# A change to a kernel

A Trainium2 kernel in Tile. Each change is traced through the code before it is run; then its result is given, and at the end why.

## The inputs

From the reference program:

~~~python
D_MODEL = 1024
BATCH = 1
SEQ = 1024
DEPTH = 2
DEC_BATCH = 8
DEC_SEQ = 1
PAST_LEN = 8192
PAGE_SIZE = 128
A_WIDTH = D_MODEL * 3 // 8
A_DK = 64
A_DV = 64
A_HEADS = A_WIDTH // A_DK
B_WIDTH = D_MODEL * 3 // 8
B_DV = 64
B_HEADS = B_WIDTH // B_DV
B_DK = B_DV // 2
B_QK = B_HEADS * B_DK
GLA_RANK = 16
GLA_TAU = 16.0
C_WIDTH = D_MODEL - A_WIDTH - B_WIDTH
C_GROUP = 16
C_GROUPS = C_WIDTH // C_GROUP
C_STATE = 64
MIX_WIDTH = A_WIDTH + B_WIDTH + C_WIDTH
CHUNK = 64
NORM_EPS = 1e-6
IN_SIZES = (A_WIDTH, A_WIDTH, A_WIDTH, A_WIDTH, B_QK, B_QK, B_WIDTH, B_WIDTH, GLA_RANK, C_WIDTH, C_WIDTH)
IN_TOTAL = sum(IN_SIZES)
kernel_name = 'hymba_style_hgrn2_gla_s5_step'
_first_inputs = setup_inputs
_narrow_inputs = setup_inputs
~~~

The reference program's inputs, by name, type and shape:

~~~text
x_prompt: float32 [1, 1024, 1024]
x_sample: float32 [8, 1, 1024]
state_hgrn: float32 [2, 8, 6, 64, 64]
state_gla: float32 [2, 8, 6, 32, 64]
state_s5_re: float32 [2, 8, 16, 64]
state_s5_im: float32 [2, 8, 16, 64]
norm_g: float32 [2, 1024]
w_in: float32 [2, 1024, 3216]
hg_lb_logits: float32 [2, 384]
hg_norm_g: float32 [2, 384]
gla_w2: float32 [2, 16, 192]
gla_b2: float32 [2, 192]
gla_norm_g: float32 [2, 384]
s5_A_re: float32 [2, 16, 64]
s5_A_im: float32 [2, 16, 64]
s5_B_re: float32 [2, 16, 64, 16]
s5_B_im: float32 [2, 16, 64, 16]
s5_C_re: float32 [2, 16, 16, 64]
s5_C_im: float32 [2, 16, 16, 64]
s5_D: float32 [2, 256]
s5_log_dt: float32 [2, 16]
s5_w_glu: float32 [2, 256, 256]
s5_b_glu: float32 [2, 256]
w_out: float32 [2, 1024, 1024]
final_norm_g: float32 [1024]
~~~

## The kernel

This version passes the check below. Parts that the changes do not touch are left out, as marked.

~~~python
import math
from contextlib import ExitStack, contextmanager
import concourse.bass as bass
import concourse.tile as tile
from concourse import mybir
from concourse._compat import with_exitstack
F32 = mybir.dt.float32
F32R = mybir.dt.float32r
I8 = mybir.dt.int8
AF = mybir.ActivationFunctionType
ALU = mybir.AluOpType
P = 128
NL = 2
T = 1024
ND = 8
NT = T + ND
KD = 8
BLK = [(0, 384), (384, 384), (768, 264)]
EPS = 1e-6
LASTU = 2
RANGE = 42.0
FLOOR = -44.0
PI = 3.14159265358979
MAGIC = 12582912.0
C1, C2, C3 = 6.28125, 0.0019350051879882812, 3.019915981956753e-07
V_NG, V_HG, V_GG, V_B2, V_BG, V_LR, V_LI, V_DT, V_FG, V_LB, V_N = 0, 8, 11, 14, 16, 18, 26, 34, 42, 50, 56
NSLOT = 16
PU, PT, PV, PX, PY, PG = 1, 4, 0, 0, 1, 1
SCALE = [(range(8), ((0, 4), (4, 8))), ((0, 1, 2, 3, 4), ((5, 8), (0, 2), (2, 5))), ((0, 1), ((2, 5), (5, 8), (0, 2)))]
@with_exitstack
def tile_hybrid_step(ctx: ExitStack, tc: tile.TileContext, a: dict, nl=NL, limit=RANGE):
    nc = tc.nc
    V, S, G, TE, SY = nc.vector, nc.scalar, nc.gpsimd, nc.tensor, nc.sync
    cst = ctx.enter_context(tc.tile_pool(name="cst", bufs=1))
    lay = ctx.enter_context(tc.tile_pool(name="lay", bufs=1))
    big = ctx.enter_context(tc.tile_pool(name="big", bufs=1))
    slots = ctx.enter_context(tc.tile_pool(name="slots", bufs=1))
    wp = ctx.enter_context(tc.tile_pool(name="wp", bufs=1))
    tp = ctx.enter_context(tc.tile_pool(name="tp", bufs=1))
    ps = ctx.enter_context(tc.tile_pool(name="ps", bufs=1, space=bass.MemoryType.PSUM))
    dram = ctx.enter_context(tc.tile_pool(name="dram", bufs=1, space=bass.MemoryType.DRAM))
    free = [f"s{i}" for i in range(NSLOT)]
    LARGE = free[:6]
    owner = {}
    cnt = [0]
    def nm(s):
        cnt[0] += 1
        return f"{s}_{cnt[0]}"
    def alloc(name, shape, dt=F32):
        assert free, f"no slot for {name}: " + str(sorted(owner.values()))
        large = math.prod(shape[1:]) > NT
        t = next((t for t in free if (t in LARGE) == large or not wide[0]), None) or next(t for t in free if not large)
        free.remove(t)
        owner[t] = name
        x = slots.tile(shape, dt, tag=t, name=nm(name), padded_shape=None)
        tag_of[id(x)] = t
        keep.append(x)
        return x
    tag_of = {}
    keep = []
    wide = [False]
    def release(x):
        t = tag_of.pop(id(x))
        del owner[t]
        free.append(t)
    def psum(tag, shape=(P, 512), dt=F32):
        n = {"g": 2, "att": 1, "o": 2, "aux": 2}[tag]
        return ps.tile(list(shape), dt, tag=tag, bufs=n, name=nm("ps_" + tag))
    def tmp(tag, shape, dt=F32, bufs=1):
        return tp.tile(list(shape), dt, tag=tag, bufs=bufs, name=nm(tag))
    threads = []
    def tick():
        for th in list(threads):
            try:
                next(th)
            except StopIteration:
                threads.remove(th)
    def spawn(gen):
        threads.append(gen)
        return gen
    def need(n, large=0):
        while len(free) < n + large or sum(t in LARGE for t in free) < large:
            yield
    def room(n=1):
        for _ in range(4000):
            if len(free) >= n:
                return
            tick()
        raise AssertionError("slots: " + str(sorted(owner.values())))
    def pause(n):
        for _ in range(n):
            yield
    class Lock:
        def __init__(self):
            self.held = False
        def take(self):
            while self.held:
                yield
            self.held = True
        def give(self):
            self.held = False
    core_lock, dec_lock = Lock(), Lock()
    decodes = [0]
    def drain_decode(n):
        while decodes[0] < n:
            tick()
    def drain(th):
        while th in threads:
            tick()
    def act(out, in_, func, **kw):
        return S.activation(out=out, in_=in_, func=func, **kw)
    @contextmanager
    def foreign():
        with tc.manual_schedule(engines={mybir.EngineType.Activation}):
            yield
            S.preload_act_table_set("natural_log_exp_and_others")
    def mm(out, lhsT, rhs, start=True, stop=True):
        TE.matmul(out=out, lhsT=lhsT, rhs=rhs, start=start, stop=stop)
    ident = cst.tile([P, P], F32, name="ident")
    maskA = cst.tile([P, 64], I8, name="maskA")
    maskB = cst.tile([P, P], I8, name="maskB")
    maskD = cst.tile([P, P], I8, name="maskD")
    ones = cst.tile([P, P], F32, name="ones")
    V.memset(ones, 1.0)
    obd = cst.tile([P, P], F32R, name="obd")
# ... lines 126 to 129 left out
    zero = cst.tile([P, 1], F32, name="zero")
    V.memset(zero, 0.0)
    epsc = cst.tile([P, 1], F32, name="epsc")
    V.memset(epsc, EPS)
    atts = [cst.tile([P, 2, 2, P], F32, name=f"atts{i}") for i in range(2)]
    hh = big.tile([P, KD, NT], F32R, name="hh")
    def blocks(dt):
        return [big.tile([P, KD, n], dt, tag=f"lo{b}", name=nm("lo")) for b, (o, n) in enumerate(BLK)]
    lo = []
    x1d = dram.tile([P, KD, NT], F32, name="x1d")
    lv = {}
    def load_layer(l):
        vec = lay.tile([P, V_N], F32, tag="vec", bufs=2, name=nm("vec"))
        SY.dma_start(out=vec, in_=a["vec"][l])
        lv["vec"] = vec
    rn = big.tile([P, NT], F32, name="rn")
    def rstd(pr, b):
        o, n = BLK[b]
        r = rn[:, o:o + n]
        t = tmp("sl", [P, 512], F32R).bitcast(F32)[:, :n]
        act(out=r, in_=pr, func=AF.Ln, scale=1.0 / 1024.0, bias=epsc)
        act(out=r, in_=r, func=AF.Exp, scale=-0.5)
        V.tensor_tensor(out=t, in0=r, in1=r, op=ALU.mult)
        V.scalar_tensor_tensor(out=t, in0=pr, scalar=1024.0 * EPS, in1=t, op0=ALU.add, op1=ALU.mult)
        V.tensor_scalar(out=t, in0=t, scalar1=-0.5 / 1024.0, scalar2=1.5, op0=ALU.mult, op1=ALU.add)
        V.tensor_tensor(out=r, in0=r, in1=t, op=ALU.mult)
    def parts(x, k, b, vec):
        o, n = BLK[b]
        g = vec[:, V_NG + k:V_NG + k + 1]
        act(out=hh[:, k, o:o + n], in_=x, func=AF.Copy, scale=g)
        V.scalar_tensor_tensor(out=lo[b][:, k, :], in0=x, scalar=g, in1=hh[:, k, o:o + n].bitcast(F32),
                               op0=ALU.mult, op1=ALU.subtract)
# ... lines 162 to 190 left out
    class WStream:
        def __init__(self):
            self.q = []
            self.ready = {}
            self.loaded = 0
            self.split = 0
            self.raw = {}
        def push(self, src, dest=None):
            self.q.append((src, dest))
            return len(self.q) - 1
        def load(self, upto):
            while self.loaded <= min(upto, 2 * len(self.q) - 1):
                i, h = divmod(self.loaded, 2)
                r = wp.tile([P, 4, P], F32, tag="raw", bufs=2, name=nm("raw"))
                SY.dma_start(out=r, in_=self.q[i][0][:, 4 * h:4 * h + 4, :])
                self.raw[self.loaded] = r
                self.loaded += 1
        def do_split(self, upto, eng=None):
            while self.split <= min(upto, 4 * len(self.q) - 1):
# ... lines 210 to 214 left out
                if dest is None:
                    wh = wp.tile([P, 2, P], F32R, tag="wh", bufs=6, name=nm("wh"))
                    wl = wp.tile([P, 2, P], F32R, tag="wl", bufs=6, name=nm("wl"))
# ... lines 218 to 226 left out
        def get(self, i, k):
            self.do_split(4 * i + k // 2)
            wh, wl = self.ready[4 * i + k // 2]
            return wh[:, k % 2, :], wl[:, k % 2, :]
    W = WStream()
    def gemm_tile(i, blocks, rhs, evac, last=True, ks=range(KD), banks="ggg"):
        for b in blocks:
            o, n = BLK[b]
# ... lines 235 to 249 left out
    def hrhs(k, b):
        o, n = BLK[b]
        return hh[:, k, o:o + n], lo[b][:, k, :]
    flags = cst.tile([P, 32], F32, name="flags")
    V.memset(flags, 0.0)
    fin = cst.tile([P, 2], F32, name="fin")
    ok = cst.tile([1, 1], mybir.dt.int32, name="ok")
    fcol = [0]
    def flag_min(x2d, scale):
        c = fcol[0]
        fcol[0] += 1
        p0 = x2d.shape[0]
        V.tensor_reduce(out=flags[:p0, c:c + 1], in_=x2d, axis=mybir.AxisListType.X, op=ALU.min)
        if scale != 1.0:
            V.tensor_scalar(out=flags[:p0, c:c + 1], in0=flags[:p0, c:c + 1], scalar1=scale, scalar2=None, op0=ALU.mult)
    def softplus_neg(out, x, scale=1.0):
        act(out=out, in_=x, func=AF.Ln, scale=scale, bias=ones[:x.shape[0], 0:1])
    def sigmoid(out, z):
        act(out=out, in_=z, func=AF.Exp, scale=-1.0)
        softplus_neg(out, out)
        act(out=out, in_=out, func=AF.Exp, scale=-1.0)
    def cmul(e, dr, di, ar, ai, br, bi, t):
        e.tensor_tensor(out=dr, in0=ar, in1=br, op=ALU.mult)
        e.tensor_tensor(out=t, in0=ai, in1=bi, op=ALU.mult)
        e.tensor_tensor(out=dr, in0=dr, in1=t, op=ALU.subtract)
        e.tensor_tensor(out=di, in0=ar, in1=bi, op=ALU.mult)
        e.tensor_tensor(out=t, in0=ai, in1=br, op=ALU.mult)
        e.tensor_tensor(out=di, in0=di, in1=t, op=ALU.add)
    def series(i):
        return (-1.0) ** (i // 2) / math.factorial(i)
    def s5_prep(l, d):
        vec = lv["vec"]
        s5w = lay.tile([P, 4, 8, 16], F32, tag="s5w", name=nm("s5w"))
        SY.dma_start(out=s5w, in_=a["s5w"][l])
        sm = lay.tile([P, 16, 8], F32, tag="sm", name=nm("sm"))
        x0 = lay.tile([P, 2, 8, 8], F32, tag="x0", name=nm("x0"))
        SY.dma_start(out=x0, in_=a["x0"][l])
        pw = lay.tile([P, 2, 9, 8], F32, tag="pw", name=nm("pw"))
        pv = lay.tile([P, 2, 7, 8], F32, tag="pv", name=nm("pv"))
        bb = lay.tile([P, 2, 8, 16], F32, tag="bb", name=nm("bb"))
        cbd = lay.tile([P, 2, 4, 32], F32, tag="cbd", name=nm("cbd"))
        G.memset(cbd, 0.0)
        so = lay.tile([P, 2, 8, 8], F32, tag="so", name=nm("so"))
        lr, li, ldt = (vec[:, c:c + 8] for c in (V_LR, V_LI, V_DT))
        dt, ld, th, mag, m8, n, r, sn, cs, t1, t2, rd, cr, ci = (sm[:, i] for i in range(14))
        act(out=dt, in_=ldt, func=AF.Exp)
        V.tensor_tensor(out=ld, in0=lr, in1=dt, op=ALU.mult)
        V.tensor_tensor(out=th, in0=li, in1=dt, op=ALU.mult)
        act(out=mag, in_=ld, func=AF.Exp)
        act(out=m8, in_=ld, func=AF.Exp, scale=8.0)
        V.tensor_scalar(out=n, in0=th, scalar1=1.0 / (2 * PI), scalar2=MAGIC, op0=ALU.mult, op1=ALU.add)
        V.tensor_scalar(out=n, in0=n, scalar1=MAGIC, scalar2=None, op0=ALU.subtract)
        V.scalar_tensor_tensor(out=r, in0=n, scalar=-C1, in1=th, op0=ALU.mult, op1=ALU.add)
        V.scalar_tensor_tensor(out=r, in0=n, scalar=-C2, in1=r, op0=ALU.mult, op1=ALU.add)
        V.scalar_tensor_tensor(out=r, in0=n, scalar=-C3, in1=r, op0=ALU.mult, op1=ALU.add)
        V.tensor_scalar(out=r, in0=r, scalar1=3.1415925, scalar2=-3.1415925, op0=ALU.min, op1=ALU.max)
        yield
        V.tensor_scalar(out=r, in0=r, scalar1=0.25, scalar2=None, op0=ALU.mult)
        V.tensor_tensor(out=n, in0=r, in1=r, op=ALU.mult)
# ... lines 309 to 312 left out
        V.scalar_tensor_tensor(out=sn, in0=sn, scalar=1.0, in1=r, op0=ALU.add, op1=ALU.mult)
        V.tensor_scalar(out=cs, in0=cs, scalar1=1.0, scalar2=None, op0=ALU.add)
        for _ in range(2):
# ... lines 316 to 320 left out
        V.tensor_tensor(out=ar, in0=mag, in1=cs, op=ALU.mult)
        V.tensor_tensor(out=ai, in0=mag, in1=sn, op=ALU.mult)
        V.tensor_tensor(out=t1, in0=lr, in1=lr, op=ALU.mult)
        V.tensor_tensor(out=t2, in0=li, in1=li, op=ALU.mult)
        V.tensor_tensor(out=t1, in0=t1, in1=t2, op=ALU.add)
        V.reciprocal(out=rd, in_=t1)
        V.tensor_scalar(out=n, in0=ar, scalar1=-1.0, scalar2=None, op0=ALU.add)
        V.tensor_tensor(out=t1, in0=n, in1=lr, op=ALU.mult)
        V.tensor_tensor(out=t2, in0=ai, in1=li, op=ALU.mult)
        V.tensor_tensor(out=t1, in0=t1, in1=t2, op=ALU.add)
        V.tensor_tensor(out=cr, in0=t1, in1=rd, op=ALU.mult)
        V.tensor_tensor(out=t1, in0=ai, in1=lr, op=ALU.mult)
        V.tensor_tensor(out=t2, in0=n, in1=li, op=ALU.mult)
        V.tensor_tensor(out=t1, in0=t1, in1=t2, op=ALU.subtract)
        V.tensor_tensor(out=ci, in0=t1, in1=rd, op=ALU.mult)
# ... lines 336 to 348 left out
        def unit(ur, ui):
            V.tensor_tensor(out=t1, in0=ur, in1=ur, op=ALU.mult)
            V.tensor_tensor(out=t2, in0=ui, in1=ui, op=ALU.mult)
            V.tensor_tensor(out=t1, in0=t1, in1=t2, op=ALU.add)
            V.tensor_scalar(out=t1, in0=t1, scalar1=-0.5, scalar2=1.5, op0=ALU.mult, op1=ALU.add)
            V.tensor_tensor(out=ur, in0=ur, in1=t1, op=ALU.mult)
            V.tensor_tensor(out=ui, in0=ui, in1=t1, op=ALU.mult)
# ... lines 356 to 370 left out
    def s5_thread(l, dd, usd, udd, ud, st, s5w, x0, pw, pv, bb, cbd, so, m8):
        sp = lay.tile([P, 2, 8], F32, tag="sp", name=nm("sp"))
        sd = lay.tile([P, 2, 4, 8], F32, tag="sd", name=nm("sd"))
        t512 = tmp("t512", [P, 512])
        st["yk"] = []
        for hf in range(2):
# ... lines 377 to 380 left out
            U = alloc("s5U", [P, 8, 136])
# ... lines 382 to 387 left out
            E_ = alloc("s5E", [P, 2, 4, P])
# ... lines 389 to 399 left out
            PB = alloc("s5PB", [P, 2, 4, P])
# ... lines 401 to 467 left out
            W_ = alloc("s5W", [P, 2, 4, P])
# ... lines 469 to 498 left out
            O_ = alloc("s5O", [P, 2, 4, P])
# ... lines 500 to 528 left out
            ysd = dram.tile([8, 16, 8, P], F32, name=nm("ysd"))
            ydd = dram.tile([P, 8], F32, name=nm("ydd"))
# ... lines 531 to 547 left out
    def prep(l):
        s5["d"] = {}
        s5["th"] = spawn(s5_prep(l, s5["d"]))
    def layer(l, slow=False):
# ... lines 552 to 563 left out
        w2 = lay.tile([96, 192], F32R, tag="w2", name=nm("w2"))
        act(out=w2, in_=w2r, func=AF.Copy)
        V.tensor_tensor(out=w2[64:96], in0=w2r[64:96], in1=w2[64:96].bitcast(F32), op=ALU.subtract)
        dd = lay.tile([16, 16], F32, tag="dd", name=nm("dd"))
        SY.dma_start(out=dd, in_=a["dd"][l])
        UC0, VB0, QB0, KB0, QK1, VA0, F0, Q0, ZC0, ZB0, ZA0 = 0, 2, 5, 6, 7, 8, 11, 12, 20, 17, 22
        usd = dram.tile([2, P, 8, P], F32, name=nm("usd"))
        udd = dram.tile([2, P, 8], F32, name=nm("udd"))
        vdd = dram.tile([8, 768], F32, name=nm("vdd"))
# ... lines 573 to 580 left out
        V.tensor_copy(out=wr[:, :, :, 0:16], in_=w3)
        V.tensor_tensor(out=wr[:, :, :, 16:32], in0=w3, in1=wr[:, :, :, 0:16].bitcast(F32), op=ALU.subtract)
        ucp = [alloc("ucp", [P, 8, P]) for _ in range(2)]
        ud = tmp("ud", [P, 2, 8])
        def ev_uc(i):
            def ev(b, p):
                o, n = BLK[b]
                m = min(n, T - o)
                ks = lambda x: x.rearrange("p (k s) -> p k s", s=8)
                V.tensor_tensor(out=ucp[i].rearrange("p s k -> p k s")[:, o // 8:(o + m) // 8, :],
                                in0=ks(p[:, :m]), in1=ks(rn[:, o:o + m]), op=ALU.mult)
                if m < n:
                    V.tensor_tensor(out=ud[:, i], in0=p[:, m:n], in1=rn[:, T:NT], op=ALU.mult)
            return ev
# ... lines 595 to 613 left out
        def start(gen):
            spawn(gen)
            while slow and threads:
                tick()
            return gen
        def ev_copy(dst):
            def f(b, p):
                o, n = BLK[b]
                V.tensor_tensor(out=dst[:, o:o + n], in0=p, in1=rn[:, o:o + n], op=ALU.mult)
            return f
# ... lines 624 to 666 left out
        def chain(*gens):
            for g in gens:
                yield from g
# ... lines 670 to 704 left out
        def values(w0, part):
            vt = big.tile([P, 3 * NT], F32, tag=f"vx{part}", name=nm("v"))[:, :3072].rearrange("p (c f) -> p c f", f=384)
            for i in range(3):
                room(1)
                f = alloc("vf", [P, NT])
                gemm_tile(wt[w0 + i], [0, 1, 2], hrhs, ev_copy(f))
                spawn(turn(vt, f, part, i))
            return vt
        def turn(vt, f, part, i):
            for h in range(2):
                p = psum("aux")
                for c in range(4):
                    t0 = (4 * h + c) * P
                    TE.transpose(out=p[:, c * P:(c + 1) * P], in_=f[:, t0:t0 + P], identity=ident)
                act(out=vt[:, 4 * h:4 * h + 4, i * P:(i + 1) * P], in_=p.rearrange("p (c f) -> p c f", f=P),
                    func=AF.Copy)
                yield
            p = psum("aux")
            TE.transpose(out=p[:8, :P], in_=f[:, T:NT], identity=ident)
            vd = tmp("vd", [8, P])
            act(out=vd, in_=p[:8, :P], func=AF.Copy)
# ... lines 726 to 728 left out
        odec = lay.tile([P, 6, 8], F32, tag="odec", name=nm("odec"))
        def decay(g, x, pr, ch, sc, plus=None):
            nch = T // ch
            for c in range(nch):
                cs = slice(c * ch, (c + 1) * ch)
                V.tensor_tensor_scan(out=g[:, cs], data0=zero[:pr].to_broadcast([pr, ch]) if plus is None else plus[:, cs],
                                     data1=x[:, cs], initial=0.0, op0=ALU.add, op1=ALU.subtract)
            yield
# ... lines 737 to 742 left out
            flag_min(bm[:, :nch], sc)
            V.tensor_tensor(out=g3, in0=g3, in1=bm[:, :nch].unsqueeze(2).to_broadcast([pr, nch, ch]), op=ALU.subtract)
            V.tensor_scalar(out=g[:, :T], in0=g[:, :T], scalar1=-RANGE / sc, scalar2=RANGE / sc, op0=ALU.max, op1=ALU.min)
            yield
            act(out=ac[:, :nch], in_=ac[:, :nch], func=AF.Exp, scale=sc)
            return ac
        def factors(s, ac, n):
            x = s[:, :64 * n].rearrange("p (v c) -> p v c", c=n)
            G.tensor_copy(out=x, in_=ac[:, :n].unsqueeze(1).to_broadcast([s.shape[0], 64, n]))
            G.memset(x[:, :, 0:1], 0.0)
        def states(s, kv, n):
            V.tensor_tensor_scan(out=s[:, :64 * n], data0=s[:, :64 * n], data1=kv[:, :64 * n], initial=0.0,
                                 op0=ALU.mult, op1=ALU.add)
        def headnorm(po, half, dst):
            sq = tmp("sq", [P, 512])
            sh = tmp("sh", [P, 512], F32R)
            sl = tmp("sl", [P, 512], F32R)
            act(out=sq, in_=po, func=AF.Square)
            act(out=sh, in_=sq, func=AF.Copy)
            V.tensor_tensor(out=sl, in0=sq, in1=sh.bitcast(F32), op=ALU.subtract)
            yield
            pn = psum("aux")
            mm(pn, obd, sh, start=True, stop=False)
            mm(pn, obd, sl, start=False, stop=True)
            rs = tmp("sq", [P, 512])
            act(out=rs, in_=pn, func=AF.Ln, scale=1.0 / 64.0, bias=epsc)
            act(out=rs, in_=rs, func=AF.Exp, scale=-0.5)
            V.tensor_tensor(out=dst[:, 512 * half:512 * half + 512], in0=po, in1=rs, op=ALU.mult)
        def decode(pr, nh, kd, f8, k8, q8, head0, u0, sin, sout):
            yield from dec_lock.take()
            qbd = tmp("qbd", [P, 8, 32])[:pr]
            G.memset(qbd, 0.0)
            for h in range(nh):
                V.tensor_copy(out=qbd[h * kd:(h + 1) * kd, :, h], in_=q8[h * kd:(h + 1) * kd, :])
            sbs = []
            for b0 in (0, 4):
                sb = tmp("dS", [P, 4, 64], bufs=2)[:pr]
                vb = tmp("dV", [P, 4, 64])[:pr]
                SY.dma_start(out=sb, in_=sin[:, b0:b0 + 4, :])
                for h in range(nh):
                    SY.dma_start(out=vb[h * kd:(h + 1) * kd], in_=vdd[b0:b0 + 4, (head0 + h) * 64:(head0 + h) * 64 + 64]
                                 .unsqueeze(0).to_broadcast([kd, 4, 64]))
                yield
                G.tensor_tensor(out=sb, in0=sb, in1=f8[:, b0:b0 + 4].unsqueeze(2).to_broadcast([pr, 4, 64]), op=ALU.mult)
                G.tensor_tensor(out=vb, in0=vb, in1=k8[:, b0:b0 + 4].unsqueeze(2).to_broadcast([pr, 4, 64]), op=ALU.mult)
                G.tensor_tensor(out=sb, in0=sb, in1=vb, op=ALU.add)
                yield
                SY.dma_start(out=sout[:, b0:b0 + 4, :], in_=sb)
                sbs.append(sb)
            yield
            po = psum("aux")
            for i, sb in enumerate(sbs):
                for b in range(4):
                    mm(po[32 * b:32 * b + 32, 64 * i:64 * i + 64], qbd[:, 4 * i + b, :], sb[:, b, :])
            stg = tmp("dV", [P, 4, 64]).rearrange("p a b -> p (a b)")[:, :P]
            act(out=stg, in_=po[:, :P], func=AF.Copy)
            po = psum("aux")
            TE.transpose(out=po[:, :P], in_=stg, identity=ident)
            stg = tmp("dO", [P, 4, 4])[:, :nh]
            act(out=stg, in_=po[:, :P].rearrange("p (b h) -> p h b", h=32)[:, :nh], func=AF.Copy)
            for h in range(nh):
                u, hf = divmod(h, 2)
                for i in range(2):
                    SY.dma_start(out=odec[64 * hf:64 * hf + 64, u0 + u, 4 * i:4 * i + 4], in_=stg[64 * i:64 * i + 64, h, :])
            dec_lock.give()
            decodes[0] += 1
        def inputs_a(s1, s2, qs, x):
            with foreign():
                act(out=s2, in_=s1, func=AF.Sigmoid, scale=-1.0)
                act(out=s1, in_=s1, func=AF.Sigmoid)
                act(out=x, in_=qs, func=AF.Sigmoid)
            V.tensor_tensor(out=qs, in0=qs, in1=x, op=ALU.mult)
        def unit_a(j, s1, s2, qs):
# ... lines 816 to 829 left out
            q8 = tmp("q8", [P, 8], bufs=6)
            d = slice(T, NT)
            act(out=k8, in_=s1[:, d], func=AF.Exp, scale=-1.0)
            if l == 0:
# ... lines 834 to 854 left out
            yield
            kt, qt = s2, qs
            yield from core_lock.take()
            yield from need(1)
            ktm = alloc("ktm", [P, 8, P])
            for h in range(2):
                p = psum("aux")
                for i in range(4):
                    t0 = 512 * h + P * i
                    TE.transpose(out=p[:, i * P:(i + 1) * P], in_=kt[:, t0:t0 + P], identity=ident)
                act(out=ktm[:, 4 * h:4 * h + 4, :].rearrange("p a b -> p (a b)"), in_=p, func=AF.Copy)
                yield
            Sp = tmp("Sp", [P, 1024])
            factors(Sp, ac, 16)
            S3 = Sp.rearrange("p (v c) -> p c v", c=16)
            yield from need(1)
            on = alloc("onorm", [P, NT])
            po = None
            asb = {}
            def kv():
                p = [psum("aux").rearrange("p (c v) -> p c v", v=64) for _ in range(2)]
                for c in range(16):
                    pr_, par = divmod(c, 2)
                    for h in range(2):
                        mm(p[par][64 * h:64 * h + 64, pr_, :], ktm[64 * par:64 * par + 64, pr_, 64 * h:64 * h + 64],
                           vA[64 * par:64 * par + 64, pr_, (2 * j + h) * 64:(2 * j + h) * 64 + 64])
                x = on[:, :T].rearrange("p (v k r) -> p r k v", k=8, r=2)
                for par in range(2):
                    V.tensor_tensor(out=x[:, par], in0=p[par], in1=ac.rearrange("p (k r) -> p r k", r=2)[:, par]
                                    .unsqueeze(2).to_broadcast([P, 8, 64]), op=ALU.mult)
                states(Sp, on, 16)
            def att(qd):
                p = psum("att", (P, 2, 512))
                for pp in range(2):
                    for par in range(2):
                        t0 = (4 * qd + 2 * pp + par) * 64
                        for h in range(2):
                            mm(p[64 * par:64 * par + 64, h, pp * 64:pp * 64 + 64], kt[64 * h:64 * h + 64, t0:t0 + 64],
                               qt[64 * h:64 * h + 64, t0:t0 + 64])
                d = atts[qd % 2]
                for par in range(2):
                    r = slice(64 * par, 64 * par + 64)
                    V.copy_predicated(out=d[r, :, :, 64 * par:64 * par + 64],
                                      mask=maskA[r].unsqueeze(1).unsqueeze(1).to_broadcast([64, 2, 2, 64]),
                                      data=p[r, :, :P].rearrange("p h (a t) -> p h a t", a=2))
            def oo(qd, po):
                d = atts[qd % 2]
                for pp in range(2):
                    pair = 2 * qd + pp
                    t0 = (pair % 4) * P
                    for h in range(2):
                        ph = slice(64 * h, 64 * h + 64)
                        mm(po[ph, t0:t0 + P], vA[:, pair, (2 * j + h) * 64:(2 * j + h) * 64 + 64], d[:, h, pp, :],
                           start=True, stop=False)
                    for c in (2 * pair, 2 * pair + 1):
                        t1 = (c % 8) * 64
                        for h in range(2):
                            ph = slice(64 * h, 64 * h + 64)
                            if c:
                                mm(po[ph, t1:t1 + 64], S3[ph, c - 1, :], qt[ph, c * 64:c * 64 + 64],
                                   start=False, stop=(c % 2 == 1))
            if j == 0:
                for x in atts:
                    G.memset(x[0:64, :, :, 64:P], 0.0)
            kv()
            att(0)
            yield
            onorm[j] = on
            po = psum("o")
            oo(0, po)
            att(1)
            yield
            oo(1, po)
            yield from headnorm(po, 0, on)
            release(ktm)
            att(2)
            sfin = tmp("sfin", [P, 64], bufs=2)
            G.tensor_copy(out=sfin, in_=S3[:, 15])
            SY.dma_start(out=a["hg_p"][l, :, j], in_=sfin)
            yield
            po = psum("o")
            oo(2, po)
            att(3)
            yield
            oo(3, po)
            release(kt)
            release(qt)
            yield from headnorm(po, 1, on)
            core_lock.give()
        def unit_b(ti, s, q, k):
            nh = 4 if ti == 0 else 2
            pr = nh * 32
            h0 = 4 * ti
            f8 = tmp("f8", [P, 8], bufs=6)[:pr]
            k8 = tmp("k8", [P, 8], bufs=6)[:pr]
# ... lines 950 to 952 left out
            V.tensor_scalar(out=q8, in0=q[:pr, T:NT], scalar1=32.0 ** -0.5, scalar2=None, op0=ALU.mult)
            spawn(decode(pr, nh, 32, f8, k8, q8, 6 + h0, 3 + 2 * ti, a[f"gl_in{ti}"][l], a[f"gl_out{ti}"][l]))
            yield from need(1)
            ep = alloc("ep", [pr, T])
# ... lines 957 to 967 left out
            for h in range(2):
                p = psum("aux")
                for i in range(4):
                    t0 = 512 * h + P * i
                    TE.transpose(out=p[:, i * pr:(i + 1) * pr], in_=k[:pr, t0:t0 + P], identity=ident[:pr, :pr])
                act(out=ktm[:, 4 * h:4 * h + 4, :].rearrange("p a b -> p (a b)"), in_=p[:, :4 * pr], func=AF.Copy)
                yield
            Sp = tmp("Sp", [P, 1024])[:pr]
            factors(Sp, ac, 8)
            S3 = Sp[:, :512].rearrange("p (v c) -> p c v", c=8)
            yield from need(1)
            on = alloc("onorm", [P, NT])
            p = psum("aux").rearrange("p (c v) -> p c v", v=64)
            for c in range(8):
                for h in range(nh):
                    mm(p[32 * h:32 * h + 32, c, :], ktm[:, c, 32 * h:32 * h + 32],
                       vB[:, c, (h0 + h) * 64:(h0 + h) * 64 + 64])
            V.tensor_tensor(out=on[:pr, :512].rearrange("p (v c) -> p c v", c=8), in0=p[:pr],
                            in1=ac[:, :8].unsqueeze(2).to_broadcast([pr, 8, 64]), op=ALU.mult)
            states(Sp, on[:pr], 8)
            sfin = tmp("sfin", [P, 64], bufs=2)[:pr]
            G.tensor_copy(out=sfin, in_=S3[:, 7])
            SY.dma_start(out=a[f"gl_p{ti}"][l], in_=sfin)
            release(ktm)
            yield
            seq = [(hp, c) for hp in range(nh // 2) for c in range(4)]
            def att(i):
                hp, c2 = seq[i]
                p = psum("att", (P, 2, 512))
                for cc in range(2):
                    t0 = (2 * c2 + cc) * P
                    for g in range(2):
                        r0 = 32 * (2 * hp + g)
                        mm(p[:, g, cc * P:cc * P + P], k[r0:r0 + 32, t0:t0 + P], q[r0:r0 + 32, t0:t0 + P])
                V.copy_predicated(out=atts[i % 2], mask=maskB.unsqueeze(1).unsqueeze(1).to_broadcast([P, 2, 2, P]),
                                  data=p[:, :, :2 * P].rearrange("p h (a t) -> p h a t", a=2))
            def oo(i, po):
                hp, c2 = seq[i]
                d = atts[i % 2]
                for cc in range(2):
                    c = 2 * c2 + cc
                    t0 = (c % 4) * P
                    if c:
                        for g in range(2):
                            hd = 2 * hp + g
                            mm(po[64 * g:64 * g + 64, t0:t0 + P], S3[32 * hd:32 * hd + 32, c - 1, :],
                               q[32 * hd:32 * hd + 32, c * P:c * P + P], start=True, stop=False)
                    for g in range(2):
                        hd = 2 * hp + g
                        mm(po[64 * g:64 * g + 64, t0:t0 + P], vB[:, c, (h0 + hd) * 64:(h0 + hd) * 64 + 64],
                           d[:, g, cc, :], start=(c == 0), stop=True)
            att(0)
            yield
            po = None
            for i in range(len(seq)):
                hp, c2 = seq[i]
                if c2 % 2 == 0:
                    po = psum("o")
                if c2 == 0:
                    if hp:
                        yield from need(1)
                        on = alloc("onorm", [P, NT])
                    onorm[3 + 2 * ti + hp] = on
                if i + 1 < len(seq):
                    att(i + 1)
                oo(i, po)
                if c2 % 2:
                    if i == len(seq) - 1:
                        release(q)
                        release(k)
                    yield from headnorm(po, c2 // 2, on)
                else:
                    yield
            core_lock.give()
        def scan_pair(f, q, k, r0, kd, head, sel, u, sfin):
            r = slice(r0, r0 + 2 * kd)
            vx_, h0 = (vA, head) if u < 3 else (vB, head - 6)
            yield from need(3)
            on = alloc("onorm", [P, NT])
            onorm[u] = on
            kv, x = alloc("kv", [P, T]), alloc("xs", [P, T])
            po = [psum("o") for _ in range(2)]
            for v in range(64):
                p = psum("att", (P, 2, 512))
                for c in range(8):
                    for g in range(2):
                        e = (h0 + g) * 64 + v
                        mm(p[r0 + g * kd:r0 + (g + 1) * kd, c // 4, (c % 4) * P:(c % 4 + 1) * P],
                           vx_[:, c, e:e + 1].to_broadcast([P, kd]), ident)
                V.tensor_tensor(out=kv[r], in0=k[r, :T], in1=p[r].rearrange("p a b -> p (a b)"), op=ALU.mult)
                V.tensor_tensor_scan(out=x[r], data0=f[r, :T], data1=kv[r], initial=0.0, op0=ALU.mult, op1=ALU.add)
                V.tensor_copy(out=sfin[r, v:v + 1], in_=x[r, T - 1:T])
                V.tensor_tensor(out=x[r], in0=x[r], in1=q[r, :T], op=ALU.mult)
                for h in range(2):
                    mm(po[h], sel[r, 63 - v:191 - v], x[r, 512 * h:512 * h + 512], start=(v == 0), stop=(v == 63))
                yield
            release(kv)
            release(x)
            yield from headnorm(po[0], 0, on)
            yield from headnorm(po[1], 1, on)
        def scan_a(j, s1, s2, qs):
            f8, k8, q8 = (tmp(t, [P, 8], bufs=6) for t in ("f8", "k8", "q8"))
            yield from need(1)
            x = alloc("x", [P, NT])
            inputs_a(s1, s2, qs, x)
            release(x)
            if l:
                V.tensor_scalar(out=s1, in0=s1, scalar1=om1[:, j:j + 1], scalar2=lb1[:, j:j + 1], op0=ALU.mult, op1=ALU.add)
                V.tensor_scalar(out=s2, in0=s2, scalar1=om1[:, j:j + 1], scalar2=None, op0=ALU.mult)
            for d, x in ((f8, s1), (k8, s2), (q8, qs)):
                V.tensor_copy(out=d, in_=x[:, T:NT])
            spawn(decode(P, 2, 64, f8, k8, q8, 2 * j, j, a["hg_in"][l, :, j], a["hg_out"][l, :, j]))
            sfin = tmp("sfin", [P, 64], bufs=2)
            yield from scan_pair(s1, qs, s2, 0, 64, 2 * j, selA, j, sfin)
            SY.dma_start(out=a["hg_p"][l, :, j], in_=sfin)
            for x in (s1, s2, qs):
                release(x)
        def scan_b(ti, s, q, k):
            nh = 4 if ti == 0 else 2
            pr = nh * 32
            f8, k8, q8 = (tmp(t, [P, 8], bufs=6)[:pr] for t in ("f8", "k8", "q8"))
            yield from need(1)
# ... lines 1090 to 1097 left out
            for d, x in ((f8, s), (k8, k), (q8, q)):
                V.tensor_copy(out=d, in_=x[:pr, T:NT])
            spawn(decode(pr, nh, 32, f8, k8, q8, 6 + 4 * ti, 3 + 2 * ti, a[f"gl_in{ti}"][l], a[f"gl_out{ti}"][l]))
            sfin = tmp("sfin", [P, 64], bufs=2)[:pr]
            for hp in range(nh // 2):
                yield from scan_pair(s, q, k, 64 * hp, 32, 6 + 4 * ti + 2 * hp, selB, 3 + 2 * ti + hp, sfin)
            SY.dma_start(out=a[f"gl_p{ti}"][l], in_=sfin)
            for x in (s, q, k):
                release(x)
        if slow:
# ... lines 1108 to 1113 left out
            for r in range(4):
                c = 63 + 64 * (r % 2)
                V.memset(selB[32 * r:32 * r + 32, c:c + 1], 1.0)
        vB = values(VB0, 1)
        room(2)
        qb0, kb0 = alloc("qb0", [P, NT]), alloc("kb0", [P, NT])
# ... lines 1120 to 1130 left out
        vA = values(VA0, 0)
# ... lines 1132 to 1142 left out
        def split_space():
            if spare:
                return spare.pop()
            room()
            return alloc("m", [P, NT], F32R)
        cb = [slice(o, o + n) for o, n in BLK]
        def gate(w, u):
            room()
            z = alloc("z", [P, NT])
            gemm_tile(w, [0, 1, 2], hrhs, ev_copy(z))
            room()
            sg = alloc("sg", [P, NT])
            for b, c in enumerate(cb):
                V.tensor_scalar(out=z[:, c], in0=z[:, c], scalar1=FLOOR, scalar2=None, op0=ALU.max)
                sigmoid(sg[:, c], z[:, c])
                G.tensor_tensor(out=z[:, c], in0=z[:, c], in1=sg[:, c], op=ALU.mult)
            release(sg)
            return z
# ... lines 1161 to 1174 left out
        def dec_norm(units):
            n = len(units)
            u0 = units[0]
            sq = tmp("dq", [P, 6, 8])
            act(out=sq[:, :n], in_=odec[:, u0:u0 + n, :], func=AF.Square)
            pn = psum("aux")
            mm(pn[:, :8 * n], obd32, sq[:, :n].rearrange("p a b -> p (a b)"))
            act(out=sq[:, :n].rearrange("p a b -> p (a b)"), in_=pn[:, :8 * n], func=AF.Ln, scale=1.0 / 64.0, bias=epsc)
            act(out=sq[:, :n], in_=sq[:, :n], func=AF.Exp, scale=-0.5)
            for i, u in enumerate(units):
                V.tensor_tensor(out=onorm[u][:, T:NT], in0=odec[:, u, :], in1=sq[:, i, :], op=ALU.mult)
        drain(th["b0"])
        drain(th["b1"])
        vx = big.tile([P, 3, NT], F32R, tag="vx1", name=nm("vx"))
# ... lines 1189 to 1204 left out
        def mrhs(k, b):
            o, n = BLK[b]
            return mh[k][:, o:o + n], ml[k][:, o:o + n]
# ... lines 1208 to 1213 left out
        ext0 = big.tile([P, 3 * NT], F32, tag="vx0", name=nm("ext"))
# ... lines 1215 to 1224 left out
        def load_xr():
            i = len(xr)
            if i < len(order):
                m, b = order[i]
                o, n = BLK[b]
                xr[m, b] = ext0[:, i % 6 * 384:i % 6 * 384 + n]
                SY.dma_start(out=xr[m, b], in_=xsrc[:, m, o:o + n])
# ... lines 1232 to 1253 left out
        def finish(b):
            o, n = BLK[b]
            pr = psum("aux")
            mm(pr[:, :n], ones, acc[b])
            rstd(pr[:, :n], b)
        def scale(b):
            o, n = BLK[b]
            x = xl[b]
            pool, groups = SCALE[b]
            for k in sorted(range(KD), key=lambda k: k in pool):
                (G if k in pool else V).tensor_tensor(out=x[:, k], in0=x[:, k], in1=rn[:, o:o + n], op=ALU.mult)
            for k, m in groups:
                SY.dma_start(out=a["yT"][:, k:m, o:o + n], in_=x[:, k:m])
        for _ in range(6):
# ... lines 1268 to 1283 left out
    def body(slow):
# ... lines 1285 to 1287 left out
        t = cst.tile([P, 4, 3], F32, name="lbt")
        V.tensor_tensor(out=t[:, 0], in0=la, in1=lb, op=ALU.max)
        V.tensor_tensor(out=t[:, 1], in0=la, in1=t[:, 0], op=ALU.subtract)
        V.tensor_tensor(out=t[:, 2], in0=lb, in1=t[:, 0], op=ALU.subtract)
        act(out=t[:, 1:3], in_=t[:, 1:3], func=AF.Exp)
        V.tensor_tensor(out=t[:, 0], in0=t[:, 1], in1=t[:, 2], op=ALU.add)
        V.reciprocal(out=t[:, 0], in_=t[:, 0])
        V.tensor_tensor(out=t[:, 1], in0=t[:, 1], in1=t[:, 0], op=ALU.mult)
        V.tensor_tensor(out=t[:, 2], in0=t[:, 2], in1=t[:, 0], op=ALU.mult)
        V.tensor_tensor(out=t[:, 3], in0=t[:, 1], in1=t[:, 2], op=ALU.add)
        V.tensor_tensor(out=lb1, in0=t[:, 3], in1=t[:, 1], op=ALU.subtract)
        V.tensor_scalar(out=om1, in0=lb1, scalar1=-1.0, scalar2=1.0, op0=ALU.mult, op1=ALU.add)
        for l in range(nl):
            layer(l, slow)
    def masks():
        for i, m in enumerate((maskA, maskB, maskD)):
            mk = tmp("dV", [P, 4, 64]).rearrange("p a b -> p (a b)")[:, :P]
            SY.dma_start(out=mk, in_=a["c_mask"][:, i])
            V.tensor_copy(out=m, in_=mk[:, :m.shape[1]])
    lb1 = cst.tile([P, 3], F32, name="lb1")
    om1 = cst.tile([P, 3], F32, name="om1")
    body(False)
    V.tensor_scalar(out=flags, in0=flags, scalar1=-limit, scalar2=None, op0=ALU.is_ge)
    V.tensor_reduce(out=fin[:, 0:1], in_=flags, axis=mybir.AxisListType.X, op=ALU.min)
    pf = psum("aux")
    TE.transpose(out=pf[:1, :P], in_=fin[:, 0:1], identity=ident)
    V.tensor_reduce(out=fin[:1, 1:2], in_=pf[:1, :P], axis=mybir.AxisListType.X, op=ALU.min)
    V.tensor_copy(out=ok, in_=fin[:1, 1:2])
# ... lines 1316 to 1318 left out
def prepare(inp):
    import numpy as np
    f = {k: np.asarray(v) for k, v in inp.items()}
    L = NL
# ... lines 1323 to 1326 left out
    at = {}
# ... lines 1328 to 1330 left out
        at[n] = acc
        acc += s
    def cols(n, i0, n_):
        return list(range(at[n] + i0, at[n] + i0 + n_))
    full = lambda n: [cols(n, i, 128) for i in range(0, 256 if n in ("uc", "zc") else 384, 128)]
    tiles = full("uc") + full("vb") + [cols("qb", 0, 128), cols("kb", 0, 128), cols("qb", 128, 64) + cols("kb", 128, 64)]
# ... lines 1337 to 1345 left out
    per = lambda v: v.reshape(L, -1, P).transpose(0, 2, 1)
# ... lines 1347 to 1372 left out
OUTS = {
# ... lines 1374 to 1377 left out
def finish(r):
    import numpy as np
    L = NL
    y = r["yT"].transpose(2, 1, 0).reshape(NT, 1024)
    hp = r["hg_p"].transpose(0, 2, 1, 3).reshape(L, 1, 6, 64, 64)
    hs = r["hg_out"].transpose(0, 3, 2, 1, 4).reshape(L, 8, 6, 64, 64)
    gp = np.concatenate([r["gl_p0"], r["gl_p1"]], 1).reshape(L, 1, 6, 32, 64)
    gs = np.concatenate([r["gl_out0"], r["gl_out1"]], 1).transpose(0, 2, 1, 3).reshape(L, 8, 6, 32, 64)
    sp = r["s5_p"].transpose(2, 0, 3, 1).reshape(2, L, 1, 16, 64)
    ss = r["s5_out"].transpose(2, 0, 4, 3, 1).reshape(2, L, 8, 16, 64)
    out = (y[:T][None], y[T:][:, None], hp, gp, sp[0], sp[1], hs, gs, ss[0], ss[1])
    return tuple(np.ascontiguousarray(v) for v in out)
def kernel(**inputs):
# ... lines 1391 to 1396 left out
    aps = {k[3:]: nc.dram_tensor(k, v.shape, _mybir.dt.from_np(v.dtype), kind="ExternalInput").ap()
           for k, v in arrays.items()}
    for k, s in OUTS.items():
        aps[k] = nc.dram_tensor(f"out_{k}", s, F32, kind="ExternalOutput").ap()
# ... lines 1401 to 1405 left out
~~~

## The check

Each version is built for the chip and then run in the instruction-level simulator with its race detector on. The run must end, and the outputs must be finite and agree with the reference within bounds. A version can fail by a data race, a semaphore race, a deadlock, NaN or inf, wrong values, a read of memory that it has not written, or a refusal by the build. The simulator fills memory that was never written with NaN and refuses most reads of bytes that still belong to an earlier tile. Tile gives a tile its slot at its first write; tiles of one tag take their slots in the order in which the code first writes them, while other ready work may be reordered; a deadlock over slots is found when the kernel is built.

## Change 1, to the kernel above

~~~diff
--- before.py
+++ after.py
@@ -115,7 +115,11 @@
             yield
             S.preload_act_table_set("natural_log_exp_and_others")
     def mm(out, lhsT, rhs, start=True, stop=True):
-        TE.matmul(out=out, lhsT=lhsT, rhs=rhs, start=start, stop=stop)
+        return TE.matmul(out=out, lhsT=lhsT, rhs=rhs, start=start, stop=stop)
+    def behind(i, others):
+        for x in others:
+            tc.add_manual_dep(getattr(i, "ins", i), getattr(x, "ins", x).name,
+                              mybir.DependencyInfo(mybir.DependencyClass.Sync, mybir.DependencyReason.DATA), reason="bank")
     ident = cst.tile([P, P], F32, name="ident")
     maskA = cst.tile([P, 64], I8, name="maskA")
     maskB = cst.tile([P, P], I8, name="maskB")
@@ -753,7 +757,7 @@
         def states(s, kv, n):
             V.tensor_tensor_scan(out=s[:, :64 * n], data0=s[:, :64 * n], data1=kv[:, :64 * n], initial=0.0,
                                  op0=ALU.mult, op1=ALU.add)
-        def headnorm(po, half, dst):
+        def headnorm(po, dst, n=512):
             sq = tmp("sq", [P, 512])
             sh = tmp("sh", [P, 512], F32R)
             sl = tmp("sl", [P, 512], F32R)
@@ -767,7 +771,8 @@
             rs = tmp("sq", [P, 512])
             act(out=rs, in_=pn, func=AF.Ln, scale=1.0 / 64.0, bias=epsc)
             act(out=rs, in_=rs, func=AF.Exp, scale=-0.5)
-            V.tensor_tensor(out=dst[:, 512 * half:512 * half + 512], in0=po, in1=rs, op=ALU.mult)
+            run = lambda x: x.rearrange("p (c t) -> p c t", t=n)
+            V.tensor_tensor(out=dst if n < 512 else run(dst), in0=run(po), in1=run(rs), op=ALU.mult)
         def decode(pr, nh, kd, f8, k8, q8, head0, u0, sin, sout):
             yield from dec_lock.take()
             qbd = tmp("qbd", [P, 8, 32])[:pr]
@@ -883,63 +888,59 @@
                     V.tensor_tensor(out=x[:, par], in0=p[par], in1=ac.rearrange("p (k r) -> p r k", r=2)[:, par]
                                     .unsqueeze(2).to_broadcast([P, 8, 64]), op=ALU.mult)
                 states(Sp, on, 16)
-            def att(qd):
+            da = [x.rearrange("p a b c -> p (a b c)").rearrange("p (h a t) -> p h a t", h=2, t=64) for x in atts]
+            def att():
                 p = psum("att", (P, 2, 512))
-                for pp in range(2):
+                for pair in range(8):
                     for par in range(2):
-                        t0 = (4 * qd + 2 * pp + par) * 64
+                        t0 = (2 * pair + par) * 64
                         for h in range(2):
-                            mm(p[64 * par:64 * par + 64, h, pp * 64:pp * 64 + 64], kt[64 * h:64 * h + 64, t0:t0 + 64],
+                            mm(p[64 * par:64 * par + 64, h, pair * 64:pair * 64 + 64], kt[64 * h:64 * h + 64, t0:t0 + 64],
                                qt[64 * h:64 * h + 64, t0:t0 + 64])
-                d = atts[qd % 2]
-                for par in range(2):
-                    r = slice(64 * par, 64 * par + 64)
-                    V.copy_predicated(out=d[r, :, :, 64 * par:64 * par + 64],
-                                      mask=maskA[r].unsqueeze(1).unsqueeze(1).to_broadcast([64, 2, 2, 64]),
-                                      data=p[r, :, :P].rearrange("p h (a t) -> p h a t", a=2))
-            def oo(qd, po):
-                d = atts[qd % 2]
-                for pp in range(2):
-                    pair = 2 * qd + pp
-                    t0 = (pair % 4) * P
-                    for h in range(2):
-                        ph = slice(64 * h, 64 * h + 64)
-                        mm(po[ph, t0:t0 + P], vA[:, pair, (2 * j + h) * 64:(2 * j + h) * 64 + 64], d[:, h, pp, :],
-                           start=True, stop=False)
-                    for c in (2 * pair, 2 * pair + 1):
-                        t1 = (c % 8) * 64
+                for i, d in enumerate(da):
+                    V.copy_predicated(out=d, mask=maskA.unsqueeze(1).unsqueeze(1).to_broadcast([P, 2, 4, 64]),
+                                      data=p[:, :, 256 * i:256 * i + 256].rearrange("p h (a t) -> p h a t", t=64))
+            def outputs(po):
+                first = [[], []]
+                for pair in range(8):
+                    for par in range(2):
+                        c = 2 * pair + par
                         for h in range(2):
                             ph = slice(64 * h, 64 * h + 64)
                             if c:
-                                mm(po[ph, t1:t1 + 64], S3[ph, c - 1, :], qt[ph, c * 64:c * 64 + 64],
-                                   start=False, stop=(c % 2 == 1))
+                                x = mm(po[par][ph, pair * 64:pair * 64 + 64], S3[ph, c - 1, :], qt[ph, c * 64:c * 64 + 64],
+                                       start=(pair == 1 - par), stop=False)
+                                if pair == 7:
+                                    first[par].append(x)
+                for pair in range(8):
+                    for par in range(2):
+                        r = slice(64 * par, 64 * par + 64)
+                        for h in range(2):
+                            x = mm(po[par][64 * h:64 * h + 64, pair * 64:pair * 64 + 64],
+                                   vA[r, pair, (2 * j + h) * 64:(2 * j + h) * 64 + 64], da[pair // 4][r, h, pair % 4, :],
+                                   start=False, stop=(pair == 7))
+                            behind(x, first[par])
             if j == 0:
                 for x in atts:
-                    G.memset(x[0:64, :, :, 64:P], 0.0)
+                    G.memset(x, 0.0)
             kv()
-            att(0)
+            att()
+            yield
             yield
             onorm[j] = on
-            po = psum("o")
-            oo(0, po)
-            att(1)
-            yield
-            oo(1, po)
-            yield from headnorm(po, 0, on)
+            po = [psum("o") for _ in range(2)]
+            outputs(po)
             release(ktm)
-            att(2)
             sfin = tmp("sfin", [P, 64], bufs=2)
             G.tensor_copy(out=sfin, in_=S3[:, 15])
             SY.dma_start(out=a["hg_p"][l, :, j], in_=sfin)
             yield
-            po = psum("o")
-            oo(2, po)
-            att(3)
-            yield
-            oo(3, po)
             release(kt)
             release(qt)
-            yield from headnorm(po, 1, on)
+            x = on[:, :T].rearrange("p (c r t) -> p r c t", r=2, t=64)
+            for par in range(2):
+                yield from headnorm(po[par], x[:, par], 64)
+                yield
             core_lock.give()
         def unit_b(ti, s, q, k):
             nh = 4 if ti == 0 else 2
@@ -990,54 +991,50 @@
             SY.dma_start(out=a[f"gl_p{ti}"][l], in_=sfin)
             release(ktm)
             yield
-            seq = [(hp, c) for hp in range(nh // 2) for c in range(4)]
-            def att(i):
-                hp, c2 = seq[i]
+            seq = [(hp, hf) for hp in range(nh // 2) for hf in range(2)]
+            def att(hp, hf):
                 p = psum("att", (P, 2, 512))
-                for cc in range(2):
-                    t0 = (2 * c2 + cc) * P
+                for cc in range(4):
+                    t0 = (4 * hf + cc) * P
                     for g in range(2):
                         r0 = 32 * (2 * hp + g)
                         mm(p[:, g, cc * P:cc * P + P], k[r0:r0 + 32, t0:t0 + P], q[r0:r0 + 32, t0:t0 + P])
-                V.copy_predicated(out=atts[i % 2], mask=maskB.unsqueeze(1).unsqueeze(1).to_broadcast([P, 2, 2, P]),
-                                  data=p[:, :, :2 * P].rearrange("p h (a t) -> p h a t", a=2))
-            def oo(i, po):
-                hp, c2 = seq[i]
-                d = atts[i % 2]
-                for cc in range(2):
-                    c = 2 * c2 + cc
-                    t0 = (c % 4) * P
-                    if c:
-                        for g in range(2):
-                            hd = 2 * hp + g
-                            mm(po[64 * g:64 * g + 64, t0:t0 + P], S3[32 * hd:32 * hd + 32, c - 1, :],
-                               q[32 * hd:32 * hd + 32, c * P:c * P + P], start=True, stop=False)
+                return p
+            def mask(p):
+                for i, d in enumerate(atts):
+                    V.copy_predicated(out=d, mask=maskB.unsqueeze(1).unsqueeze(1).to_broadcast([P, 2, 2, P]),
+                                      data=p[:, :, 256 * i:256 * i + 256].rearrange("p h (a t) -> p h a t", a=2))
+            def outputs(hp, hf, po):
+                for cc in range(4):
+                    c = 4 * hf + cc
                     for g in range(2):
                         hd = 2 * hp + g
-                        mm(po[64 * g:64 * g + 64, t0:t0 + P], vB[:, c, (h0 + hd) * 64:(h0 + hd) * 64 + 64],
-                           d[:, g, cc, :], start=(c == 0), stop=True)
-            att(0)
-            yield
-            po = None
-            for i in range(len(seq)):
-                hp, c2 = seq[i]
-                if c2 % 2 == 0:
-                    po = psum("o")
-                if c2 == 0:
+                        if c:
+                            mm(po[64 * g:64 * g + 64, cc * P:cc * P + P], S3[32 * hd:32 * hd + 32, c - 1, :],
+                               q[32 * hd:32 * hd + 32, c * P:c * P + P], start=(cc == 1 - hf), stop=False)
+                for cc in range(4):
+                    for g in range(2):
+                        hd = 2 * hp + g
+                        mm(po[64 * g:64 * g + 64, cc * P:cc * P + P],
+                           vB[:, 4 * hf + cc, (h0 + hd) * 64:(h0 + hd) * 64 + 64], atts[cc // 2][:, g, cc % 2, :],
+                           start=False, stop=(cc == 3))
+            mask(att(*seq[0]))
+            yield
+            for i, (hp, hf) in enumerate(seq):
+                if hf == 0:
                     if hp:
                         yield from need(1)
                         on = alloc("onorm", [P, NT])
                     onorm[3 + 2 * ti + hp] = on
+                yield
+                po = psum("o")
+                outputs(hp, hf, po)
                 if i + 1 < len(seq):
-                    att(i + 1)
-                oo(i, po)
-                if c2 % 2:
-                    if i == len(seq) - 1:
-                        release(q)
-                        release(k)
-                    yield from headnorm(po, c2 // 2, on)
+                    mask(att(*seq[i + 1]))
                 else:
-                    yield
+                    release(q)
+                    release(k)
+                yield from headnorm(po, on[:, 512 * hf:512 * hf + 512])
             core_lock.give()
         def scan_pair(f, q, k, r0, kd, head, sel, u, sfin):
             r = slice(r0, r0 + 2 * kd)
@@ -1063,8 +1060,8 @@
                 yield
             release(kv)
             release(x)
-            yield from headnorm(po[0], 0, on)
-            yield from headnorm(po[1], 1, on)
+            yield from headnorm(po[0], on[:, :512])
+            yield from headnorm(po[1], on[:, 512:T])
         def scan_a(j, s1, s2, qs):
             f8, k8, q8 = (tmp(t, [P, 8], bufs=6) for t in ("f8", "k8", "q8"))
             yield from need(1)
~~~

### Trace

1. The hunks, in order.
- `mm` returns its instruction; new `behind` adds Sync edges between instructions.
- `headnorm(po, dst, n=512)`: the caller passes the `dst` slice; the last multiply uses `[P, c, n]` views.
- unit_a: `da` views `atts` as `[P, 2, 4, 64]`; `att()` fills both banks of tag `att` once; `outputs` fills two `o` tiles `po[par]`; `behind` is called; the memset covers all of `atts`; `headnorm` writes strided `x[:, par]`.
- unit_b: `seq` is (hp, hf); `att` fills 512 columns per bank; `mask` writes both `atts`; `outputs` issues state matmuls, then value matmuls, with `start=(cc == 1 - hf)`; `behind` is not called.
- scan_pair: `on[:, :512]`, `on[:, 512:T]` passed to `headnorm`.

2. PSUM space. Tags: `g` 2 banks, `att` 1×2 banks, `o` 2, `aux` 2, total 8, unchanged. unit_a now holds both `o` slots at once, under `core_lock`; the earlier `o` tiles are finished by `headnorm` reads issued before `core_lock.give()`. No slot cycle follows from the printed lines. The lock taking in unit_b is left out.

3. `headnorm` shapes. n=512: `run(dst)`, `run(po)`, `run(rs)` are all `[P, 1, 512]`. n=64: `x[:, par]` is `[P, 8, 64]`, as are `run(po)` and `run(rs)`. `po[par]` column `pair*64+t` holds token `(2*pair+par)*64+t`; `x` maps (c, r, t) to `128c+64r+t`. These agree. One PSUM input, one SBUF input. The scan_pair slices equal the old halves.

4. unit_a `att`. Bank h gets lhsT rows `64h..64h+63` only, so each bank sees one row tile. `pair` 0..7 gives columns 0..511, both `par` give all partitions, so `data` is fully written. The start flag clears bits, not data. `da[i][r, h, a]` is pair `4i+a`, matching `da[pair // 4][r, h, pair % 4]`. `maskA` is `[P, 64]` and was used per half before, so the whole-tile broadcast gives the same mask. Masked-out places come from `G.memset(x, 0.0)` at j == 0; j = 1, 2 write the same places. Closed, given the old assumption that unit_b's use of `atts` precedes j == 0.

5. unit_a `outputs`, flags. par=0: pair 0 has c=0 and is skipped; pair 1 starts (1 == 1−0), for h=0 on partitions 0–63 and h=1 on 64–127, clearing the whole bank's bits per quadrant. Pairs 2..7 overwrite on clear bits. par=1: pair 0 (c=1) starts. In the second loop, pair 0 of par=0 finds clear bits and overwrites; all else accumulates. Correct.

6. unit_a row tiles. State matmuls use row tile `64h`, output partitions `64h..`; value matmuls use row tile `64*par` into both halves of `po[par]`. So `po[0][64:128]` is written from rows 64 and then rows 0. The Trainium skill, "PSUM — Partial Sum Buffer", states that different row tiles may not access one bank at once and that software must synchronise them. `behind(x, first[par])` makes every value matmul wait on the pair-7 state matmuls of that bank, and matmuls complete in program order, so those cover all earlier ones. The state matmuls h=0 and h=1 share a bank on disjoint quadrants, a form the old `oo` had too and which the per-quadrant rule permits. Whether the builder accepts `add_manual_dep` with class Sync is not shown; the call form matches the NoSync one.

7. unit_b `att` and `mask`. Bank g gets rows `32*(2hp+g)` only. cc 0..3 fills 512 columns. `atts[i][:, g, a]` is cc `2i+a`, matching `atts[cc // 2][:, g, cc % 2]`. `mask(att(*seq[i+1]))` is written after `outputs`, so the overwrite of `atts` follows its reads. The zeros outside `maskB` are as in the old code for unit_b.

8. unit_b row tiles. State matmuls run at rows `32*hd` with K=32, value matmuls with K=128 into the same quadrants, with no `behind`. The skill's measured collision is between row tiles of one tiling mode; here the modes differ, and the old `oo` had that adjacency. A bank conflict is possible but not established.

9. unit_b flags, hf=0. c = cc. cc=0 is skipped by `if c`. `start=(cc == 1 - 0)` is true at cc=1 for g=0 and g=1: the first write in each half of the bank starts. cc=2, 3 overwrite on clear bits. Value cc=0 overwrites columns 0–127; cc=1..3 accumulate. Correct.

10. unit_b flags, hf=1. c = 4..7, none skipped. `start=(cc == 1 - 1)`, so cc=0 starts. Does the start fall on a later write, clearing an earlier partial sum? No: cc=0 is the first write, columns 0–127, for both g. cc=1..3 overwrite on clear bits, then values cc=0..3 accumulate on set bits. Each column block gets state plus value. `S3[.., c-1]` runs 3..6, within 8. Correct.

11. `on` in unit_b. The first `on` holds kv data in `on[:pr, :512]`, consumed by `states` into `Sp` before `headnorm` overwrites it. For ti=0, hp=1, hf=0 a new `on` is allocated and both halves get written. `release(q)`, `release(k)` come after the last `outputs`. In unit_a, `release(kt)` and `release(qt)` follow `att` and `outputs`, the last readers; `ktm` is last read in `kv()`.

12. Yields. The number of yields in unit_a changes, which shifts interleaving and slot allocation. `sq` (bufs=1) is allocated before a yield in `headnorm`, and `core_lock` keeps a second `headnorm` out. The extra yield between unit_a's two `headnorm` calls leaves `po[1]` live, with no other `o` user in the printed fast path outside `core_lock`. `gemm_tile` and parts of unit_a and unit_b are left out. The decode path uses `aux` only. `drain` ticks until the threads end, so counts do not matter there.

13. Manual edges and cycles. Each `behind` edge points from a later matmul to an earlier one on the same queue; the targets depend on `Sp` and `qt` only. No cycle forms. 32 value matmuls carry 2 edges each per unit.

14. Weighing. Flags, indices and masks check out in both units. No certain fault was found. The riskiest access is the value matmul into `po[par]` from another row tile in unit_a, closed by `behind(x, first[par])`. Remaining risks are the unguarded mixed-mode writes in unit_b, now with several state writes sharing the bank, and the simulator's handling of a column block whose first write has `start=False`, which the written-bit rule makes an overwrite. The forecast is a pass.

Verdict before the run: it passes the check (chance of passing: 66 in 100).

### Result

The version failed with a data race.

~~~text
PsumBankConflict: PSUM bank conflict (core 0): PE WRITE(ps_o_484_3372) and the earlier PE WRITE(ps_o_484_3372) both use PSUM bank 3, partitions 64-95, and nothing orders them: the earlier instruction is PE instruction #1692 and engine PE is only synchronized with PE instructions through #1639. PSUM collision: two Tensor Engine matmuls from different row tiles (stationary operands at SBUF partitions 64 and 0, tiling mode 64x64) write the same PSUM bank quadrant (partitions 64-127 and 64-127) without ordering. The PE array runs different row tiles of one tiling mode concurrently; on trn2 this is NRT error 1004 (PSUM_COLLISION) at 4 or more fp32 columns per matmul and silently wrong sums at 1-2 columns.
Prior Instruction I-3401 :  PE Matmult out=[dt.float32@ps_o_484_3372_set+33216:[[512, 64], [1, 64]]] in=[dt.float32@qs_402_2787_set+66944:[[1032, 64], [1, 64]], dt.float32@Sp_469_3239_set+65549:[[1024, 64], [16, 64]]] start_tensor_calc=False stop_tensor_calc=False tile_size=(64, 64) tile_position=(64, 64) 
Current Instruction I-3405 :  PE Matmult out=[dt.float32@ps_o_484_3372_set+32768:[[512, 64], [1, 64]]] in=[dt.float32@atts0_92_set+256:[[512, 64], [1, 64]], dt.float32@v_253_1925_set+64:[[3096, 64], [1, 64]]] start_tensor_calc=False stop_tensor_calc=False tile_size=(64, 64) tile_position=(0, 64) 
~~~

## Trying a fix

I-3401 writes column 448 of `po[0]` from row tile 64 (pair 7, h=1, S3 index 13). I-3405 writes column 0 on the same partitions from row tile 0 (pair 0, h=1). `behind` names I-3401, yet PE is synchronized only through #1639, short of #1692: the edge between two PE instructions gave queue order, no completion wait. The split of value matmuls into 64-row halves made both mode 64x64. The order can pass through another engine: a Vector read of each finished state bank, put before its values, keeps the split. A possible related slip: unit_a's `da` now fills partitions 64-127 at columns below 64 of each 128 block, which unit_b's `maskB` leaves alone; unless a left-out line clears `atts`, layer 1 would sum them, so unit_b clears `atts` too.

~~~diff
--- before.py
+++ after.py
@@ -902,5 +902,5 @@
                                       data=p[:, :, 256 * i:256 * i + 256].rearrange("p h (a t) -> p h a t", t=64))
             def outputs(po):
-                first = [[], []]
+                first = []
                 for pair in range(8):
                     for par in range(2):
@@ -909,8 +909,9 @@
                             ph = slice(64 * h, 64 * h + 64)
                             if c:
-                                x = mm(po[par][ph, pair * 64:pair * 64 + 64], S3[ph, c - 1, :], qt[ph, c * 64:c * 64 + 64],
-                                       start=(pair == 1 - par), stop=False)
-                                if pair == 7:
-                                    first[par].append(x)
+                                mm(po[par][ph, pair * 64:pair * 64 + 64], S3[ph, c - 1, :], qt[ph, c * 64:c * 64 + 64],
+                                   start=(pair == 1 - par), stop=False)
+                for par in range(2):
+                    first.append(V.tensor_copy(out=on[:, 7 * par:7 * par + 7],
+                                               in_=po[par].rearrange("p (c t) -> p c t", t=64)[:, 1:, 0]))
                 for pair in range(8):
                     for par in range(2):
@@ -920,5 +921,5 @@
                                    vA[r, pair, (2 * j + h) * 64:(2 * j + h) * 64 + 64], da[pair // 4][r, h, pair % 4, :],
                                    start=False, stop=(pair == 7))
-                            behind(x, first[par])
+                            behind(x, [first[par]])
             if j == 0:
                 for x in atts:
@@ -1019,4 +1020,6 @@
                            vB[:, 4 * hf + cc, (h0 + hd) * 64:(h0 + hd) * 64 + 64], atts[cc // 2][:, g, cc % 2, :],
                            start=False, stop=(cc == 3))
+            for x in atts:
+                G.memset(x, 0.0)
             mask(att(*seq[0]))
             yield
~~~

Each Vector copy reads columns that pairs 1 to 7 have written, so it waits for the state matmuls; the value matmuls then wait for the copy through a cross-engine edge and the shared bank. The copies land in `on`, whose kv data `states` has consumed and which `headnorm` overwrites, so no space is added. The memsets restore zeros for `maskB`. Remaining risks are how the manual edge is handled and left-out lines. Chance of passing: 80 in 100.

The patched version stopped with an error in the simulator.

~~~text
RuntimeError: Attempt to read from psum tensor ps_o_484_3376 but that data is in the middle of an accumulation group. 
~~~

### A second try, on top of the first

The row-tile conflict is not reported any more, but the first patch fell short: its Vector copy, most likely the new read of `po[par]`, takes columns from a group still open. All state matmuls carry `stop=False`; `stop` comes only with the values of pair 7, after the copy, and the simulator refuses such a read. The completion wait must come without reading `po[par]` while its group is open. Every state matmul reads `S3[ph, c - 1, :]` with c - 1 from 0 to 14, so each reads one of `Sp[:, 0:15]`. Clearing those columns afterwards on Vector must await them all; only `S3[:, 15]` is needed later. Adding the resulting zero to `da` makes every value matmul wait for Vector through its own operand, so `behind` is needless.

~~~diff
--- before.py
+++ after.py
@@ -117,8 +117,4 @@
     def mm(out, lhsT, rhs, start=True, stop=True):
         return TE.matmul(out=out, lhsT=lhsT, rhs=rhs, start=start, stop=stop)
-    def behind(i, others):
-        for x in others:
-            tc.add_manual_dep(getattr(i, "ins", i), getattr(x, "ins", x).name,
-                              mybir.DependencyInfo(mybir.DependencyClass.Sync, mybir.DependencyReason.DATA), reason="bank")
     ident = cst.tile([P, P], F32, name="ident")
     maskA = cst.tile([P, 64], I8, name="maskA")
@@ -902,5 +898,4 @@
                                       data=p[:, :, 256 * i:256 * i + 256].rearrange("p h (a t) -> p h a t", t=64))
             def outputs(po):
-                first = []
                 for pair in range(8):
                     for par in range(2):
@@ -911,15 +906,15 @@
                                 mm(po[par][ph, pair * 64:pair * 64 + 64], S3[ph, c - 1, :], qt[ph, c * 64:c * 64 + 64],
                                    start=(pair == 1 - par), stop=False)
-                for par in range(2):
-                    first.append(V.tensor_copy(out=on[:, 7 * par:7 * par + 7],
-                                               in_=po[par].rearrange("p (c t) -> p c t", t=64)[:, 1:, 0]))
+                V.memset(Sp[:, 0:15], 0.0)
+                for d in atts:
+                    d = d.rearrange("p a b c -> p (a b c)")
+                    V.tensor_scalar(out=d, in0=d, scalar1=Sp[:, 0:1], scalar2=None, op0=ALU.add)
                 for pair in range(8):
                     for par in range(2):
                         r = slice(64 * par, 64 * par + 64)
                         for h in range(2):
-                            x = mm(po[par][64 * h:64 * h + 64, pair * 64:pair * 64 + 64],
-                                   vA[r, pair, (2 * j + h) * 64:(2 * j + h) * 64 + 64], da[pair // 4][r, h, pair % 4, :],
-                                   start=False, stop=(pair == 7))
-                            behind(x, [first[par]])
+                            mm(po[par][64 * h:64 * h + 64, pair * 64:pair * 64 + 64],
+                               vA[r, pair, (2 * j + h) * 64:(2 * j + h) * 64 + 64], da[pair // 4][r, h, pair % 4, :],
+                               start=False, stop=(pair == 7))
             if j == 0:
                 for x in atts:
~~~

Both links are now ordinary tile dependencies across engines: Vector overwrites `Sp` after TensorE read it, and TensorE reads `atts` after Vector rewrote it. No PSUM read happens inside an open group and no space is added. Adding zero changes no product, and `sfin` reads untouched columns. Remaining risk: how the simulator closes a group whose `stop` comes only at pair 7, and values or left-out lines that the earlier stops hid. Chance of passing: 77 in 100.

The patched version passed the check.

The run confirms that the order through Vector satisfies the race check; it was not run on a chip. The patch cures the fault, but all value matmuls wait for all state matmuls, also those of the other bank and those whose row tile agrees, which the rule does not ask for, and `behind` is gone. The memset in unit_b rests on left-out lines and is unproven alone. The first patch's run stopped at the PSUM read, so it did not test the edge from the copy to the value matmuls.

## Why change 1 failed

The rule that decides the case, from the message: row tiles of one tiling mode run concurrently, so two of them may write one bank quadrant only with a completion wait or an explicit drain between. Tile gives two TensorE accesses to one bank of one tile, with no other engine's access between them, queue order and no more.

Before the change the value matmul read `vA[:, pair, ...]` on 128 rows, another tiling mode than that of the state matmuls, and each bank quadrant had its state matmuls from one row tile, so the check found no conflict.

The first patch met a second rule, of the simulator: a PSUM read inside an open accumulation group is refused. The Trainium skill, "PSUM — Partial Sum Buffer", states that the hardware allows such a read when it is synchronised.

On a chip, overlapping writes would raise error 1004, since 64 columns are above the 4 from which the message reports it (not run).

The trace in hindsight. Step 6 found the right hazard and closed it wrongly: "`behind(x, first[par])` makes every value matmul wait on the pair-7 state matmuls of that bank". It questioned only whether the builder accepts the call, not whether a `Sync` edge becomes a completion wait when both ends come from `TE.matmul`. Each `copy_predicated` was written before both loops and did not wait for the state matmuls, so no other engine stood between them. Step 13 noted "on the same queue" but tested only for cycles. Step 14 repeated the false closure. Step 7 held that "The zeros outside `maskB` are as in the old code for unit_b". But unit_a's `da` now writes partitions 64-127 below column 64 of each 128 block, so in layer 1 those places are not zero unless a left-out line clears `atts`; no run printed here shows this fault.

Step 8's mixed-mode writes in unit_b remain in the patched version. The simulator accepts them; that settles nothing for the chip (not run).

To carry over. When a change makes matmuls of one tiling mode write one PSUM bank quadrant from different row tiles, check that a real completion wait or an explicit drain separates them. A manual edge between two TensorE instructions gave none here; a chain through a VectorE instruction did.
